# A change to a kernel

A Trainium2 kernel in Tile. Each change is traced through the code before it is run; then its result is given, and at the end why.

## The inputs

From the reference program:

~~~python
D_MODEL = 1024
BATCH = 1
SEQ = 512
DEPTH = 1
HEAD_DIM = 64
RWKV_WIDTH = D_MODEL // 2
MOBA_WIDTH = D_MODEL - RWKV_WIDTH
RWKV_HEADS = RWKV_WIDTH // HEAD_DIM
MOBA_HEADS = MOBA_WIDTH // HEAD_DIM
DECAY_RANK = 32
AAA_RANK = 32
GATE_RANK = 96
GN_EPS = 64e-5
L2_EPS = 1e-12
MOBA_BLOCK = 256
MOBA_TOPK = 3
Q_CHUNK = 128
N_GROUPS = 4
EXPERTS_PER_GROUP = 8
D_EXPERT = 256
EXPERT_TOPK = 2
LN_EPS = 1e-5
DEEPNORM_ALPHA = float((2 * DEPTH) ** 0.25)
DEEPNORM_BETA = float((8 * DEPTH) ** -0.25)
NEG_INF = -1e30
RWKV_SPLITS = (RWKV_WIDTH, RWKV_WIDTH, RWKV_WIDTH, DECAY_RANK, AAA_RANK, GATE_RANK)
MOBA_SPLITS = (MOBA_WIDTH, MOBA_WIDTH, MOBA_WIDTH)
RWKV_COLS = sum(RWKV_SPLITS)
IN_COLS = RWKV_COLS + sum(MOBA_SPLITS)
kernel_name = "rwkv7_moba_hier_moe_deepnorm"
_drawn_inputs = setup_inputs
def setup_inputs(seed: int = 0) -> dict:
    key = jax.random.key(seed)
    ks = jax.random.split(key, 32)
    f32 = jnp.float32
    D = D_MODEL
    nrm = lambda k, shape, s: jax.random.normal(k, shape, f32) * s
    return {
        "x": nrm(ks[0], (BATCH, SEQ, D), 1.0),
        "w_in": nrm(ks[1], (D, IN_COLS), D ** -0.5),
        "mu_shift": jax.random.uniform(ks[2], (RWKV_COLS,), f32),
        "w0": nrm(ks[3], (RWKV_WIDTH,), 0.5),
        "w_lora_up": nrm(ks[4], (DECAY_RANK, RWKV_WIDTH), 0.1 * DECAY_RANK ** -0.5),
        "a0": nrm(ks[5], (RWKV_WIDTH,), 0.1),
        "a_lora_up": nrm(ks[6], (AAA_RANK, RWKV_WIDTH), 0.1 * AAA_RANK ** -0.5),
        "g_lora_up": nrm(ks[7], (GATE_RANK, RWKV_WIDTH), GATE_RANK ** -0.5),
        "k_k": 0.85 + nrm(ks[8], (RWKV_WIDTH,), 0.05),
        "k_a": 1.0 + nrm(ks[9], (RWKV_WIDTH,), 0.05),
        "r_k": nrm(ks[10], (RWKV_HEADS, HEAD_DIM), 0.1),
        "gn_w": 1.0 + nrm(ks[11], (RWKV_WIDTH,), 0.01),
        "gn_b": nrm(ks[12], (RWKV_WIDTH,), 0.01),
        "w_out": nrm(ks[13], (D, D), DEEPNORM_BETA * D ** -0.5),
        "ln1_g": 1.0 + nrm(ks[14], (D,), 0.01),
        "ln1_b": nrm(ks[15], (D,), 0.01),
        "w_group": nrm(ks[16], (D, N_GROUPS), D ** -0.5),
        "b_group": nrm(ks[17], (N_GROUPS,), 0.01),
        "w_expert": nrm(ks[18], (D, N_GROUPS * EXPERTS_PER_GROUP), D ** -0.5),
        "b_expert": nrm(ks[19], (N_GROUPS * EXPERTS_PER_GROUP,), 0.01),
        "w1_exp": nrm(ks[20], (N_GROUPS, EXPERTS_PER_GROUP, D, D_EXPERT), D ** -0.5),
        "w3_exp": nrm(ks[21], (N_GROUPS, EXPERTS_PER_GROUP, D, D_EXPERT), D ** -0.5),
        "w2_exp": nrm(ks[22], (N_GROUPS, EXPERTS_PER_GROUP, D_EXPERT, D), DEEPNORM_BETA * D_EXPERT ** -0.5),
        "ln2_g": 1.0 + nrm(ks[23], (D,), 0.01),
        "ln2_b": nrm(ks[24], (D,), 0.01),
    }
def setup_inputs(seed=0):
    import zlib
    import numpy as np
    out = dict(_drawn_inputs(seed))
    spreads = {}
    factors = {'w_lora_up': 8.0,
     'a0': 3.434,
     'a_lora_up': 4.569,
     'k_k': 8.0,
     'k_a': 3.345,
     'gn_w': 8.0,
     'gn_b': 8.0,
     'ln1_g': 3.723,
     'ln1_b': 3.895,
     'b_group': 8.0,
     'b_expert': 6.824,
     'ln2_g': 5.815,
     'ln2_b': 5.697}
    for name, (base, spread) in spreads.items():
        noise = np.random.default_rng([zlib.crc32(name.encode()), seed]).standard_normal(out[name].shape)
        drawn = base * np.exp(spread * noise) if base else spread * noise
        out[name] = __import__('jax').numpy.asarray(drawn.astype(out[name].dtype))
    for name, factor in factors.items():
        out[name] = (out[name] * factor).astype(out[name].dtype)
    return out
~~~

## The kernel

This version passes the check below.

~~~python
from contextlib import ExitStack
import numpy as np
import concourse.bass as bass
import concourse.tile as tile
from concourse import mybir
from concourse._compat import with_exitstack
F32 = mybir.dt.float32
F32R = mybir.dt.float32r
BF = mybir.dt.bfloat16
I32 = mybir.dt.int32
AF = mybir.ActivationFunctionType
OP = mybir.AluOpType
AX = mybir.AxisListType
ALPHA = float(2.0 ** 0.25)
NEGC = float(np.exp(-0.5))
NE = 32
CAP = 64
BASE = 7416
XW = 2784
EARLY = [
    ("tri", 130), ("bdone", 128), ("i64", 64), ("m16d", 64), ("minc", 64),
    ("mstr", 128), ("m16", 128), ("m32", 128), ("d16", 16), ("bm16", 8), ("hsel", 4),
    ("sel", 15 * 128),
]
LATE = [("ident", 128), ("iota512", 512)]
MID = [("cen", 128), ("qs", 4), ("nsig", 8), ("tie", 8), ("idc", 12), ("iota64", 64), ("tris", 128), ("lim", 7)]
def const_array(which):
    p = np.arange(128)
    h, s = p // 64, p % 64
    c = {}
    tri = np.zeros((128, 2, 65), np.float32)
    for k in range(65):
        for cc in range(2):
            tri[:, cc, k] = (h == cc) * ((s < k).astype(np.float32) - (s < 32).astype(np.float32))
    c["tri"] = tri.reshape(128, 130)
    c["ident"] = np.eye(128)
    same = (h[:, None] == h[None, :]).astype(np.float32)
    c["bdone"] = same
    c["cen"] = np.eye(128) - same / 64.0
    t = np.arange(64)
    c["i64"] = (s[:, None] == t[None, :])
    c["m16d"] = (s[:, None] // 16 == t[None, :] // 16) & (s[:, None] < t[None, :])
    c["minc"] = s[:, None] <= t[None, :]
    c["mstr"] = same * (s[:, None] < s[None, :])
    c["m16"] = same * ((s[:, None] // 32 == s[None, :] // 32) & (s[:, None] % 32 < 16) & (s[None, :] % 32 >= 16))
    c["m32"] = same * ((s[:, None] < 32) & (s[None, :] >= 32))
    c["d16"] = (p[:, None] % 16 == np.arange(16)[None, :])
    c["bm16"] = (p[:, None] // 16 == np.arange(8)[None, :])
    hs = (h[:, None] == np.arange(2)[None, :]).astype(np.float32)
    c["hsel"] = np.concatenate([hs, hs / 64.0], 1)
    sel = np.zeros((128, 15, 128), np.float32)
    for sp in range(15):
        sel[:, sp, :] = p[:, None] == (16 * (p // 16) + sp)[None, :]
    c["sel"] = sel.reshape(128, -1)
    c["iota64"] = np.broadcast_to(np.arange(1, 65), (128, 64))
    c["iota512"] = np.broadcast_to(np.arange(512), (128, 512))
    c["idc"] = np.stack([np.stack([0 * p + i, p, 0 * p + 1], 1) for i in range(4)], 1)
    c["tie"] = np.broadcast_to(8 - np.arange(8), (128, 8))
    c["lim"] = np.broadcast_to(64 * np.arange(1, 8), (128, 7))
    hh = 2.0 ** (2 - np.arange(8))
    c["qs"] = 1.0 / hh[2 * np.arange(4)[None, :] + h[:, None]]
    c["nsig"] = np.broadcast_to(-0.125 * hh, (128, 8))
    c["tris"] = (p[:, None] < p[None, :])
    return np.concatenate([np.asarray(c[n], np.float32).reshape(128, w) for n, w in which], 1)
def bias_array():
    p = np.arange(128)[:, None]
    u = np.arange(512)[None, :] - 384
    return np.where(u > p, np.float32(-8e30), (u - p).astype(np.float32)).astype(np.float32)
PC = {n: i for i, n in enumerate(
    ["muG"] + [f"mu{q}{hp}" for hp in range(4) for q in "KRV"] + ["muA"]
    + [f"{q}{hp}" for q in ("kk", "ka", "rk", "a0", "gw", "gb") for hp in range(4)])}
NPC = len(PC)
class Arena:
    def __init__(self, t, n, off=0):
        self.t = t
        self.free_list = [(off, n)]
        self.used = {}
    def alloc(self, n):
        n = (n + 7) // 8 * 8
        for i, (o, m) in enumerate(self.free_list):
            if m >= n:
                self.free_list[i] = (o + n, m - n)
                if m == n:
                    self.free_list.pop(i)
                self.used[o] = n
                return o
        return None
    def free(self, o):
        n = self.used.pop(o)
        self.free_list.append((o, n))
        self.free_list.sort()
        m = []
        for a, b in self.free_list:
            if m and m[-1][0] + m[-1][1] == a:
                m[-1] = (m[-1][0], m[-1][1] + b)
            else:
                m.append((a, b))
        self.free_list = m
class Buf:
    def __init__(self, n, arenas):
        for a in arenas:
            o = a.alloc(n)
            if o is not None:
                self.A, self.o, self.n = a, o, n
                return
        raise MemoryError(f"{n} words: free {[a.free_list for a in arenas]}")
    @property
    def f(self):
        return self.A.t[:, self.o:self.o + self.n]
    @property
    def g(self):
        return self.f.bitcast(F32)
    @property
    def i(self):
        return self.f.bitcast(I32)
    @property
    def b(self):
        return self.A.t.bitcast(BF)[:, 2 * self.o:2 * (self.o + self.n)]
    def free(self):
        self.A.free(self.o)
def v3(ap, a):
    return ap.rearrange("p (a b) -> p a b", a=a)
def v4(ap, a, b):
    return ap.rearrange("p (a b c) -> p a b c", a=a, b=b)
IOTA = sum(w for n, w in MID[:[n for n, _ in MID].index("iota64")])
LAB, CUR = {}, [""]
@with_exitstack
def layer(ctx: ExitStack, tc: tile.TileContext, xT, xt, wb, wad, pc, wla, al, gl, cst, cst2, cst3, abias, wout,
          lnp, wr, br, wex, out, dbg=None):
    nc = tc.nc
    PE, V, S, P, SP = nc.tensor, nc.vector, nc.scalar, nc.gpsimd, nc.sync
    pool = ctx.enter_context(tc.tile_pool(name="sb", bufs=1))
    pps = ctx.enter_context(tc.tile_pool(name="ps", bufs=1, space=bass.MemoryType.PSUM))
    pdr = ctx.enter_context(tc.tile_pool(name="dr", bufs=1, space=bass.MemoryType.DRAM))
    base = Arena(pool.tile([128, BASE], F32, name="base"), BASE)
    B = [pps.tile([128, 512], F32, name=f"bank{i}") for i in range(8)]
    hdram = pdr.tile([512, 1024], F32, name="hdram")
    rot, serial = {}, {}
    lab = CUR
    def area(tag, dt=F32):
        n = {"a": 4096, "b": 2048, "x": XW}[tag[0]]
        k = serial[tag] = serial.get(tag, 0) + 1
        return Arena(pool.tile([128, n], dt, name=f"{tag}_{k}", tag=tag, bufs=1), n)
    def bank(ids):
        k = rot.get(ids, 0)
        rot[ids] = k + 1
        return B[ids[k % len(ids)]]
    def T(n, *where):
        return Buf(n, where or (base,))
    def note(ins):
        LAB[ins.ins.name] = lab[0]
        return ins
    def mm(o, l, r, start=True, stop=True):
        return note(PE.matmul(o, l, r, start=start, stop=stop, skip_group_check=True))
    def tp(o, i):
        return note(PE.transpose(o, i, late("ident")))
    def bc(ap, n):
        return ap[:, None, :].to_broadcast([128, n, ap.shape[1]])
    def rsqrt(y, x, t):
        V.tensor_scalar(t.bitcast(I32), x.bitcast(I32), 1, None, op0=OP.logical_shift_right)
        V.tensor_scalar(y.bitcast(I32), t.bitcast(I32), -1.0, float(0x5F3759DF), op0=OP.mult, op1=OP.add)
        for _ in range(3):
            V.tensor_tensor(t, y, y, op=OP.mult)
            V.scalar_tensor_tensor(t, t, -0.5, x, op0=OP.mult, op1=OP.mult)
            V.scalar_tensor_tensor(y, t, 1.5, y, op0=OP.add, op1=OP.mult)
    CE, CL, CM = (sum(w for _, w in q) for q in (EARLY, LATE, MID))
    HB = T(4096)
    Cl = T(CL)
    IDX, GT, NX, SUM, SML = T(32), T(16), T(8), T(8), T(48)
    Gl, SG = T(512), T(512)
    PCt, OM, HA, Cm = T(NPC), T(14), T(8), T(CM)
    H0 = Arena(base.t, 2048, HB.o)
    yo = [HB.f[:, 2048 + 512 * j:2560 + 512 * j] for j in range(4)]
    hb = v3(HB.f, 4)
    idf, idi = IDX.f[:, 0:16], IDX.i[:, 16:32]
    A = {i: area(f"a{i}", F32R if i < 2 else F32) for i in range(7)}
    BB = {i: area(f"b{i}", F32R if i < 2 else F32) for i in range(7)}
    XA = area("x")
    xraw = T(4096, A[3])
    xh, xl = T(4096, A[0]), T(4096, A[1])
    xr3 = v3(xraw.f, 8)
    Wad = T(256)
    SP.dma_start(Wad.f, wad)
    for q in range(4):
        SP.dma_start(xraw.f[:, q * 1024:(q + 1) * 1024], xT[:, q * 1024:(q + 1) * 1024])
    SP.dma_start(PCt.f, pc)
    order = [0, 1, 2, 3, 4, 5, 6] + [13, 14, 15, 16, 17, 18] + [7, 8, 9] + list(range(19, 25)) + [10, 11, 12]
    wseq = [wb[k] for k in order] + [wout[k] for k in range(8)]
    raws = [T(1024, BB[2]) for _ in range(2)]
    wsets = [(T(1024, BB[r]), T(1024, BB[r])) for r in range(2)]
    nload = [0]
    def load_w():
        k = nload[0]
        if k < len(wseq):
            SP.dma_start(raws[k % 2].f, wseq[k])
            nload[0] += 1
    load_w()
    Ce = T(CE, XA)
    offs = {}
    for which, buf in ((EARLY, Ce), (LATE, Cl), (MID, Cm)):
        o = 0
        for n, w in which:
            offs[n] = (buf, o, w)
            o += w
    def cc(n):
        buf, o, w = offs[n]
        return buf.f[:, o:o + w]
    late = cc
    DW, AD, Wla, Al = (T(512, A[2]) for _ in range(4))
    SP.dma_start(Wla.f[0:33], wla)
    SP.dma_start(Al.f, al)
    load_w()
    SP.dma_start(Ce.f, cst)
    SP.dma_start(Cl.f, cst2)
    SP.dma_start(Cm.f, cst3)
    SP.dma_start(Gl.f[0:96], gl)
    V.tensor_scalar(OM.f, PCt.f[:, 0:14], -1.0, 1.0, op0=OP.mult, op1=OP.add)
    def pcol(n):
        return PCt.f[:, PC[n]:PC[n] + 1]
    def omc(n):
        return OM.f[:, PC[n]:PC[n] + 1]
    V.tensor_scalar(HA.f[:, 0:4], PCt.f[:, PC["a00"]:PC["a00"] + 4], 0.5, None, op0=OP.mult)
    V.tensor_scalar(HA.f[:, 4:8], PCt.f[:, PC["ka0"]:PC["ka0"] + 4], 0.5, None, op0=OP.mult)
    PB = (0, 1)
    LB = (2, 3)
    lab[0] = "ad"
    psad = bank(LB)
    for k in range(8):
        g = k // 2
        mm(psad[32 * g:32 * g + 32, :], Wad.f[:, 32 * k:32 * k + 32], xr3[:, k, :], start=(k % 2 == 0), stop=(k % 2 == 1))
    for q in range(8):
        s = slice(q * 512, (q + 1) * 512)
        S.activation(xh.f[:, s], xraw.f[:, s], AF.Copy)
        V.tensor_tensor(xl.f[:, s], xraw.f[:, s], xh.g[:, s], op=OP.subtract)
    def shift_evac(ps, o, col):
        S.activation(o, ps, AF.Copy, scale=omc(col))
        V.scalar_tensor_tensor(o[:, 1:], ps[:, 0:511], pcol(col), o[:, 1:], op0=OP.mult, op1=OP.add)
    shift_evac(psad, AD.f, "muA")
    Wad.free()
    xh3, xl3 = v3(xh.f, 8), v3(xl.f, 8)
    nsplit = [0]
    def split_w(sets=None):
        k = nsplit[0]
        nsplit[0] += 1
        hi, lo = (sets or wsets)[k % 2]
        raw = raws[k % 2]
        S.activation(hi.f, raw.f, AF.Copy)
        P.tensor_tensor(lo.f, raw.f, hi.g, op=OP.subtract)
        load_w()
        return hi, lo
    def proj(ps):
        hi, lo = split_w()
        h3, l3 = v3(hi.f, 8), v3(lo.f, 8)
        for k in range(8):
            mm(ps, h3[:, k, :], xh3[:, k, :], start=(k == 0), stop=False)
            mm(ps, h3[:, k, :], xl3[:, k, :], start=False, stop=False)
            mm(ps, l3[:, k, :], xh3[:, k, :], start=False, stop=(k == 7))
    lab[0] = "G0"
    psg = bank(PB)
    proj(psg)
    G0 = T(512, A[4])
    shift_evac(psg, G0.f, "muG")
    S.activation(DW.f[0:32], G0.f[96:128], AF.Tanh)
    P.memset(DW.f[32:33], 1.0)
    S.activation(SG.f[0:96], G0.f[0:96], AF.Tanh, scale=0.5)
    P.tensor_scalar(SG.f[0:96], SG.f[0:96], 0.5, 0.5, op0=OP.mult, op1=OP.add)
    G0.free()
    xraw.free()
    st = {}
    fac = T(32)
    smls = [T(8), T(8)]
    CH = [(T(128), T(128)) for _ in range(2)]
    AX_ = {0: A[4], 1: BB[4], 2: A[4], 3: BB[4]}
    QK = [(T(512, A[5]), T(512, A[5])) for _ in range(4)]
    vt = T(2048, BB[6])
    def feat(hp):
        lab[0] = f"feat{hp}"
        d = st[hp] = {}
        c8 = lambda t: v3(t, 8)
        k, kks, kkn, k2, sig = (T(512, A[3]) for _ in range(5))
        E, Ei = T(520, A[3]), T(520, A[3])
        th = T(512, A[2])
        AR, BKt = d["AR"], d["BK"] = T(1024, AX_[hp]), T(1024, AX_[hp])
        Vt, bv = d["V"], d["bv"] = T(512, A[4]), T(512, A[4])
        sig3 = v3(sig.f, 4)
        ar = c8(AR.f)
        E3, Ei3 = v3(E.f, 8), v3(Ei.f, 8)
        ps = bank(LB)
        for i in range(4):
            mm(ps[:, 128 * i:128 * i + 128], DW.f[0:33, 128 * i:128 * i + 128], Wla.f[0:33, 128 * hp:128 * hp + 128])
        S.activation(sig.f, ps, AF.Tanh, scale=0.5)
        P.tensor_scalar(sig.f, sig.f, 0.5, 0.5, op0=OP.mult, op1=OP.add)
        ps = bank(LB)
        mm(ps, Al.f[:, 128 * hp:128 * hp + 128], AD.f)
        S.activation(th.f, ps, AF.Tanh, bias=HA.f[:, hp:hp + 1], scale=0.5)
        ps = bank(PB)
        proj(ps)
        shift_evac(ps, k.f, f"muK{hp}")
        S.activation(kks.f, k.f, AF.Square, scale=pcol(f"kk{hp}"))
        pn = bank(LB)
        for i in range(4):
            mm(pn[:, 2 * i:2 * i + 2], kks.f[:, 128 * i:128 * i + 128], cc("hsel")[:, 0:2], start=(i == 0))
        nx = T(24)
        V.tensor_scalar(nx.f[:, 0:8], pn[:, 0:8], 1e-24, None, op0=OP.max)
        rsqrt(nx.f[:, 8:16], nx.f[:, 0:8], nx.f[:, 16:24])
        pi = bank(LB)
        for i in range(4):
            for h in range(2):
                mm(pi[64 * h:64 * h + 64, 128 * i:128 * i + 128],
                   nx.f[:, 8 + 2 * i + h:9 + 2 * i + h].to_broadcast([128, 64]), late("ident"), start=(i == 0))
        nx.free()
        V.scalar_tensor_tensor(kkn.f, k.f, pcol(f"kk{hp}"), pi, op0=OP.mult, op1=OP.mult)
        for q in range(2):
            pe = bank(LB)
            for i in range(2):
                mm(pe[:, 130 * i:130 * i + 130], sig3[:, 2 * q + i, :], cc("tri"))
            S.activation(E.f[:, 260 * q:260 * q + 260], pe[:, 0:260], AF.Exp, scale=-NEGC)
            S.activation(Ei.f[:, 260 * q:260 * q + 260], pe[:, 0:260], AF.Exp, scale=NEGC)
        V.scalar_tensor_tensor(ar[:, :, 0:64], c8(kkn.f), -1.0, E3[:, :, 0:64], op0=OP.mult, op1=OP.mult)
        V.scalar_tensor_tensor(kkn.f, th.f, 1.0, kkn.f, op0=OP.add, op1=OP.mult)
        P.tensor_scalar(k2.f, th.f, -1.0, HA.f[:, 4 + hp:5 + hp], op0=OP.add, op1=OP.mult)
        V.scalar_tensor_tensor(k2.f, k2.f, 1.0, k.f, op0=OP.add, op1=OP.mult)
        V.scalar_tensor_tensor(c8(BKt.f[:, 0:512]), c8(kkn.f), 0.5, Ei3[:, :, 1:65], op0=OP.mult, op1=OP.mult)
        P.tensor_tensor(c8(BKt.f[:, 512:1024]), c8(k2.f), Ei3[:, :, 1:65], op=OP.mult)
        V.tensor_tensor(fac.f[:, 8 * hp:8 * hp + 7], E3[:, 0:7, 64], Ei3[:, 1:8, 0], op=OP.mult)
        ps = bank(PB)
        proj(ps)
        r = kks
        shift_evac(ps, r.f, f"muR{hp}")
        P.tensor_tensor(ar[:, :, 64:128], c8(r.f), E3[:, :, 1:65], op=OP.mult)
        V.scalar_tensor_tensor(r.f, r.f, pcol(f"rk{hp}"), k2.f, op0=OP.mult, op1=OP.mult)
        ps = bank(PB)
        proj(ps)
        shift_evac(ps, Vt.f, f"muV{hp}")
        pn = bank(LB)
        mm(pn, cc("bdone"), r.f)
        V.tensor_tensor(bv.f, pn, Vt.f, op=OP.mult)
        P.tensor_scalar(bv.f, bv.f, pcol(f"gb{hp}"), None, op0=OP.add)
        for t in (k, kks, kkn, k2, E, Ei, sig, th):
            t.free()
    def attn_qk(m):
        lab[0] = f"qk{m}"
        ps = bank(PB)
        proj(ps)
        S.activation(QK[m][0].f, ps, AF.Copy, scale=cc("qs")[:, m:m + 1])
        ps = bank(PB)
        proj(ps)
        V.tensor_copy(QK[m][1].f, ps)
        ps = bank(PB)
        proj(ps)
        vf = T(512, A[2])
        S.activation(vf.f, ps, AF.Copy)
        pt = bank(LB)
        for j in range(4):
            tp(pt[:, 128 * j:128 * j + 128], vf.f[:, 128 * j:128 * j + 128])
        S.activation(v3(vt.f, 4)[:, :, 128 * m:128 * m + 128], v3(pt, 4), AF.Copy)
        vf.free()
    def attn(i):
        n = 128 * (i + 1)
        po = B[1]
        for m in range(4):
            lab[0] = f"att{i}"
            q, k = QK[m]
            sml = smls[m % 2].f
            mx, nm, sm, ri = (sml[:, 2 * j:2 * j + 2] for j in range(4))
            scs = SC[m % 2]
            for h in range(2):
                hs = slice(64 * h, 64 * h + 64)
                ps = B[2 + h]
                mm(ps[:, 0:n], q.f[hs, 128 * i:128 * i + 128], k.f[hs, 0:n])
                V.tensor_tensor_reduce(scs[h].f[:, 0:n], ps[:, 0:n], DT.f[:, 512 - n:512], 1.0, -3e38,
                                       op0=OP.add, op1=OP.max, accum_out=mx[:, h:h + 1])
            V.tensor_tensor(nm, mx, cc("nsig")[:, 2 * m:2 * m + 2], op=OP.mult)
            for h in range(2):
                S.activation(scs[h].f[:, 0:n], scs[h].f[:, 0:n], AF.Exp, bias=nm[:, h:h + 1],
                             scale=0.125 * 2.0 ** (2 - 2 * m - h), accum_out=sm[:, h:h + 1])
            V.reciprocal(ri, sm)
            for h in range(2):
                P.tensor_scalar(scs[h].f[:, 0:n], scs[h].f[:, 0:n], ri[:, h:h + 1], None, op0=OP.mult)
                pp = B[0]
                for j in range(i + 1):
                    tp(pp[:, 128 * j:128 * j + 128], scs[h].f[:, 128 * j:128 * j + 128])
                S.activation(PT[h].f[:, 0:n], pp[:, 0:n], AF.Copy)
            for j in range(i + 1):
                for h in range(2):
                    mm(po[64 * h:64 * h + 64, 128 * m:128 * m + 128],
                       v3(vt.f, 4)[:, j, 128 * m + 64 * h:128 * m + 64 * h + 64], PT[h].f[:, 128 * j:128 * j + 128],
                       start=(j == 0 and m == 0), stop=(j == i))
        y_h, y_l = YB[i % 2]
        S.activation(y_h.f, po, AF.Copy)
        V.tensor_tensor(y_l.f, po, y_h.g, op=OP.subtract)
    def pre(hp, W, RB):
        lab[0] = f"pre{hp}"
        d = st[hp]
        AR, Vt = v3(d["AR"].f, 8), v3(d["V"].f, 8)
        BD = [T(1024, *W) for _ in range(2)]
        bd = [v3(t.f, 8) for t in BD]
        for w in range(2):
            P.memset(bd[w][0:64, :, 64:128], 0.0)
            P.memset(bd[w][64:128, :, 0:64], 0.0)
            src = v3(d["BK"].f[:, 512 * w:512 * w + 512], 8)
            for h in range(2):
                q = slice(64 * h, 64 * h + 64)
                S.activation(bd[w][q, :, q], src[q], AF.Copy)
        T16, T32, RB_, KB_, VB, RH = (T(1024, *W) for _ in range(6))
        AkT = T(1024, *W)
        t16, t32, arb, ark, vb, rh, akt = (v3(t.f, 8) for t in (T16, T32, RB_, KB_, VB, RH, AkT))
        Tc, z, zt = T(128, *W), T(128, *W), T(128, *W)
        tc3, z3, zt3 = (v3(t.f, 8) for t in (Tc, z, zt))
        pr = T(256, *W)
        P.memset(vb[0:64, :, 64:128], 0.0)
        P.memset(vb[64:128, :, 0:64], 0.0)
        for g in range(2):
            cs = slice(4 * g, 4 * g + 4)
            pa, pk = bank(RB), bank(RB)
            pa4, pk4 = v3(pa, 4), v3(pk, 4)
            for c in range(4):
                mm(pa4[:, c, :], bd[0][:, 4 * g + c, :], AR[:, 4 * g + c, :])
            for c in range(4):
                mm(pk4[:, c, :], bd[1][:, 4 * g + c, :], AR[:, 4 * g + c, :])
            V.tensor_tensor(v3(pr.f, 4), pa4[:, :, 0:64], bc(cc("m16d"), 4), op=OP.mult)
            V.tensor_reduce(tc3[:, cs, :], pr.f.rearrange("p (c q t) -> p c t q", c=4, q=4), axis=AX.X, op=OP.add)
            for dst, src, m in ((t16, pa4, "m16"), (t32, pa4, "m32"), (akt, pk4, "mstr")):
                V.tensor_tensor(dst[:, cs, :].rearrange("p c (h t) -> p c h t", h=2),
                                src[:, :, None, 0:64].to_broadcast([128, 4, 2, 64]),
                                cc(m).rearrange("p (h t) -> p h t", h=2)[:, None].to_broadcast([128, 4, 2, 64]),
                                op=OP.mult)
            V.tensor_tensor(arb[:, cs, 0:64], pa4[:, :, 64:128], bc(cc("minc"), 4), op=OP.mult)
            V.tensor_tensor(ark[:, cs, 0:64], pk4[:, :, 64:128], bc(cc("minc"), 4), op=OP.mult)
        V.tensor_copy(z3, bc(cc("d16"), 8))
        sel = v3(cc("sel"), 15)
        for s in range(15):
            if s % 4 == 0:
                psl = bank(RB)
            o = v3(psl, 4)[:, s % 4, :]
            mm(o, sel[:, s, :], Tc.f)
            o3 = v3(o, 8)
            V.tensor_tensor(zt3[:, :, s + 1:], o3[:, :, s + 1:], z3[:, :, s:s + 1].to_broadcast([128, 8, 15 - s]), op=OP.mult)
            V.tensor_tensor(z3[:, :, s + 1:], z3[:, :, s + 1:], zt3[:, :, s + 1:], op=OP.add)
        for g in range(2):
            cs = slice(4 * g, 4 * g + 4)
            for src, dst in ((bd[0], arb), (bd[1], ark)):
                pt = bank(RB)
                for c in range(4):
                    tp(v3(pt, 4)[:, c, :], src[:, 4 * g + c, :])
                S.activation(dst[0:64, cs, 64:128], v3(pt, 4)[0:64, :, 0:64], AF.Copy)
                V.tensor_copy(dst[64:128, cs, 64:128], v3(pt, 4)[64:128, :, 64:128])
            for wh in range(2):
                pt = bank(RB)
                for c in range(4):
                    src = AR[:, 4 * g + c, 0:64] if wh == 0 else Vt[:, 4 * g + c, :]
                    tp(v3(pt, 4)[0:64, c, :], src)
                pt4 = v3(pt, 4)
                if wh == 0:
                    S.activation(rh[0:64, cs, 0:64], pt4[0:64, :, 0:64], AF.Copy)
                    V.tensor_copy(rh[64:128, cs, 0:64], pt4[0:64, :, 64:128])
                else:
                    S.activation(vb[0:64, cs, 0:64], pt4[0:64, :, 0:64], AF.Copy)
                    V.tensor_copy(vb[64:128, cs, 64:128], pt4[0:64, :, 64:128])
            pv = bank(RB)
            for c in range(4):
                mm(v3(pv, 4)[:, c, :], akt[:, 4 * g + c, :], vb[:, 4 * g + c, :])
            S.activation(rh[0:64, cs, 64:128], v3(pv, 4)[0:64, :, 0:64], AF.Copy)
            V.tensor_copy(rh[64:128, cs, 64:128], v3(pv, 4)[64:128, :, 64:128])
        for t in (AkT, pr, zt, Tc, *BD):
            t.free()
        qg, oh = AR, v3(d["BK"].f, 8)
        bufs, G = [], []
        for g in range(2):
            cs = slice(4 * g, 4 * g + 4)
            Z, X, Y, WB = T(512, *W), T(512, *W), T(512, *W), T(1024, *W)
            bufs += [Z, X, Y, WB]
            P.tensor_tensor(Z.f.rearrange("p (c q t) -> p c q t", c=4, q=8),
                            z3[:, cs, None, :].to_broadcast([128, 4, 8, 16]),
                            cc("bm16")[:, None, :, None].to_broadcast([128, 4, 8, 16]), op=OP.mult)
            wb5 = WB.f.rearrange("p (c w h j) -> p c w h j", c=4, w=2, h=2)
            P.memset(wb5[0:64, :, :, 1, :], 0.0)
            P.memset(wb5[64:128, :, :, 0, :], 0.0)
            G.append((g, cs, Z, X, Y, v3(Z.f, 4), v3(X.f, 4), v3(Y.f, 4), wb5, v4(WB.f, 4, 2)))
        def both(banks, work, evac):
            for g, cs, Z, X, Y, z4, x4, y4, wb5, w4 in G:
                ps = B[RB[banks[g]]]
                for c in range(4):
                    work(v3(ps, 4)[:, c, :], c, 4 * g + c, z4[:, c, :], x4[:, c, :], y4[:, c, :])
                evac(ps, g, Z, X, Y)
        def copy(g, o, i):
            if g == 0:
                S.activation(o, i, AF.Copy)
            else:
                V.tensor_copy(o, i)
        both((0, 1), lambda o, c, k, z, x, y: tp(o, z), lambda ps, g, Z, X, Y: copy(g, X.f, ps))
        both((2, 0), lambda o, c, k, z, x, y: mm(o, t16[:, k, :], x), lambda ps, g, Z, X, Y: copy(g, Y.f, ps))
        both((1, 2), lambda o, c, k, z, x, y: mm(o, y, z),
             lambda ps, g, Z, X, Y: V.tensor_tensor(Z.f, ps, Z.f, op=OP.add))
        both((0, 1), lambda o, c, k, z, x, y: mm(o, z, rh[:, k, :], start=(c == 0), stop=False),
             lambda ps, g, Z, X, Y: copy(g, X.f, ps))
        both((2, 2), lambda o, c, k, z, x, y: mm(o, t32[:, k, :], x), lambda ps, g, Z, X, Y: copy(g, Y.f, ps))
        both((0, 1), lambda o, c, k, z, x, y: mm(o, z, y, start=False), lambda *a: None)
        for g, cs, Z, X, Y, z4, x4, y4, wb5, w4 in G:
            p14 = B[RB[g]].rearrange("p (c w j) -> p c w j", c=4, w=2)
            S.activation(wb5[0:64, :, :, 0, :], p14[0:64], AF.Copy)
            V.tensor_copy(wb5[64:128, :, :, 1, :], p14[64:128])
        for g, cs, Z, X, Y, z4, x4, y4, wb5, w4 in G:
            pq, po = (B[RB[2]], B[RB[0]]) if g == 0 else (B[RB[1]], B[RB[2]])
            for c in range(4):
                mm(v3(pq, 4)[:, c, :], w4[:, c, 0, :], arb[:, 4 * g + c, :])
            for c in range(4):
                mm(v3(po, 4)[:, c, :], w4[:, c, 1, :], arb[:, 4 * g + c, :], stop=False)
                mm(v3(po, 4)[:, c, :], vb[:, 4 * g + c, :], ark[:, 4 * g + c, :], start=False)
            V.tensor_tensor(qg[:, cs, 64:128], v3(pq, 4)[:, :, 0:64], AR[:, cs, 64:128], op=OP.add)
            V.tensor_tensor(qg[:, cs, 0:64], v3(pq, 4)[:, :, 64:128], bc(cc("i64"), 4), op=OP.add)
            S.activation(oh[:, cs, :], v3(po, 4), AF.Copy)
        for t in bufs + [z, T16, T32, RB_, KB_, VB, RH]:
            t.free()
        d["V"].free()
    def chain(hp, cb):
        lab[0] = f"chain{hp}"
        d = st[hp]
        qg, oh = v3(d["AR"].f, 8), v3(d["BK"].f, 8)
        Y = yo[hp]
        ST, SB_ = CH[hp % 2]
        P.memset(SB_.f, 0.0)
        P.tensor_copy(Y[:, 0:64], oh[:, 0, 0:64])
        for h in range(2):
            q = slice(64 * h, 64 * h + 64)
            P.tensor_copy(SB_.f[q, q], oh[q, 0, 64:128])
        for c in range(1, 8):
            ps = bank(cb)
            tp(ps[:, 128:256], SB_.f)
            S.activation(ST.f, ps[:, 128:256], AF.Copy, scale=fac.f[:, 8 * hp + c - 1:8 * hp + c])
            mm(ps[:, 0:128], ST.f, qg[:, c, :])
            if c < 7:
                for h in range(2):
                    q = slice(64 * h, 64 * h + 64)
                    V.tensor_tensor(SB_.f[q, q], ps[q, 0:64], oh[q, c, 64:128], op=OP.add)
            V.tensor_tensor(Y[:, 64 * c:64 * c + 64], ps[:, 64:128], oh[:, c, 0:64], op=OP.add)
        for t in (d["AR"], d["BK"]):
            t.free()
    def gnorm(hp, GB):
        lab[0] = f"gn{hp}"
        d = st[hp]
        Y = yo[hp]
        yc, sq = T(512, A[4], BB[4]), T(512, A[4], BB[4])
        pcn = bank(GB)
        mm(pcn, cc("cen"), Y)
        S.activation(sq.f, pcn, AF.Square)
        S.activation(yc.f, pcn, AF.Copy)
        pv = bank(GB)
        for i in range(4):
            mm(pv[:, 2 * i:2 * i + 2], sq.f[:, 128 * i:128 * i + 128], cc("hsel")[:, 2:4], start=(i == 0))
        nx = T(24)
        V.tensor_scalar(nx.f[:, 0:8], pv[:, 0:8], 64e-5, None, op0=OP.add)
        rsqrt(nx.f[:, 8:16], nx.f[:, 0:8], nx.f[:, 16:24])
        pi = bank(GB)
        for i in range(4):
            for h in range(2):
                mm(pi[64 * h:64 * h + 64, 128 * i:128 * i + 128],
                   nx.f[:, 8 + 2 * i + h:9 + 2 * i + h].to_broadcast([128, 64]), late("ident"), start=(i == 0))
        nx.free()
        V.scalar_tensor_tensor(yc.f, yc.f, pcol(f"gw{hp}"), pi, op0=OP.mult, op1=OP.mult)
        P.tensor_tensor(yc.f, yc.f, d["bv"].f, op=OP.add)
        pg = bank(GB)
        mm(pg, Gl.f[0:96, 128 * hp:128 * hp + 128], SG.f[0:96])
        V.tensor_tensor(Y, yc.f, pg, op=OP.mult)
        for t in (yc, sq, d["bv"]):
            t.free()
    RB = (4, 5, 6)
    CB_, GB = (7,), LB
    W = (A[6], BB[3], BB[5], H0, A[2])
    feat(0)
    pre(0, W, RB)
    chain(0, CB_)
    for j in range(1, 4):
        if j > 1:
            attn_qk(2 * j - 4)
            attn_qk(2 * j - 3)
        feat(j)
        gnorm(j - 1, GB)
        pre(j, W, RB)
        chain(j, CB_)
    for t in (DW, AD, Wla, Al):
        t.free()
    SC = [[T(512, A[3]) for _ in range(2)] for _ in range(2)]
    PT = [T(512, A[3]) for _ in range(2)]
    DT = T(512, A[3])
    SP.dma_start(DT.f, abias)
    A[2] = area("a2", F32R)
    YB = [(T(512, A[2]), T(512, A[2])) for _ in range(2)]
    attn(3)
    attn(2)
    gnorm(3, (6, 7))
    LNP = T(2048, BB[3])
    for j in range(2):
        SP.dma_start(LNP.f[:, 1024 * j:1024 * j + 1024], lnp[j:j + 1, :].to_broadcast([128, 1024]))
    P.tensor_scalar(LNP.f[:, 0:1024], LNP.f[:, 0:1024], -0.125, None, op0=OP.mult)
    lab[0] = "split"
    for t in (xh, xl, *wsets[0], *wsets[1]):
        t.free()
    yh, yl = ([T(512, BB[0], BB[1]) for _ in range(4)] for _ in range(2))
    WO = [(T(1024, A[0], A[1]), T(1024, A[0], A[1])) for _ in range(4)]
    def split_o(f):
        w = WO[f]
        split_w([w, w])
    for f in range(4):
        split_o(f)
        S.activation(yh[f].f, yo[f], AF.Copy)
        V.tensor_tensor(yl[f].f, yo[f], yh[f].g, op=OP.subtract)
    for i in range(4):
        SP.dma_start(hb[:, i, :], xt[:, 1024 * i:1024 * i + 1024])
    def oproj(ps, fs, yy, ns):
        for f in fs:
            y_h, y_l = yy(f)
            first, last = f == fs[0], f == fs[-1]
            mm(ps, y_h, WO[f][0].f[:, ns], start=first, stop=False)
            mm(ps, y_h, WO[f][1].f[:, ns], start=False, stop=False)
            mm(ps, y_l, WO[f][0].f[:, ns], start=False, stop=last)
    lab[0] = "opa"
    for i in range(4):
        for n in range(2):
            ps = bank((4, 5))
            ns = slice(512 * n, 512 * n + 512)
            oproj(ps, range(4), lambda f: (yh[f].f[:, 128 * i:128 * i + 128], yl[f].f[:, 128 * i:128 * i + 128]), ns)
            V.scalar_tensor_tensor(hb[:, i, ns], hb[:, i, ns], ALPHA, ps, op0=OP.mult, op1=OP.add)
    A[6], A[4] = area("a6", F32R), area("a4", F32R)
    WO += [(T(1024, A[6], A[4]), T(1024, A[6], A[4])) for _ in range(4)]
    for f in range(4, 8):
        split_o(f)
    for t in (Ce, Gl, SG, fac, *CH[0], *CH[1]):
        t.free()
    GA = [T(1024)]
    P.memset(GA[0].f, 0.0)
    SA, SB = [0, 1, 3, 5, 2, 4, 6], [4, 0, 1, 3, 2, 5]
    wa_, wb_ = {}, {}
    def load_a(e, ids):
        wa_[e] = area(f"a{ids[e % len(ids)]}").t
        lab[0] = f"La{e}"
        SP.dma_start(wa_[e], wex[e, :, 0:4096])
    def load_b(e, ids, eng=SP):
        wb_[e] = area(f"b{ids[e % len(ids)]}").t
        lab[0] = f"Lb{e}"
        return eng.dma_start(wb_[e], wex[e, :, 4096:6144])
    for e in range(2):
        load_a(e, SA)
        load_b(e, SB)
    load_a(2, SA)
    WR, BR, CBt = T(288), T(36), T(128)
    SP.dma_start(WR.f, wr)
    SP.dma_start(BR.f, br[0:1, :].to_broadcast([128, 36]))
    onesb, trisb = CBt.b[:, 0:128], CBt.b[:, 128:256]
    P.memset(onesb, 1.0)
    P.tensor_copy(trisb, late("tris"))
    Mb = T(64)
    mb = v3(Mb.b, 4)
    SMs = [T(400, BB[5]), T(400, BB[5])]
    HTr, rrs = T(1024, BB[5]), [T(80, BB[5]) for _ in range(2)]
    BB[2] = area("b2")
    OHt, LT = [T(256, BB[2]) for _ in range(2)], T(1024, BB[2])
    so = [0, 0]
    def small(n):
        o = so[0]
        so[0] += n
        return SMs[so[1]].f[:, o:o + n]
    def lnorm(src, dst, g, b, sums=None, tmp=None):
        x, y, t = small(4), small(4), small(4)
        if sums is None:
            mv, stt = small(2), small(12)
            for n in range(2):
                V.bn_stats(stt[:, 6 * n:6 * n + 6], src[:, 512 * n:512 * n + 512])
            V.bn_aggr(mv, stt)
            mean = mv[:, 0:1]
            V.tensor_scalar(x[:, 0:1], mv[:, 1:2], 1e-5, None, op0=OP.add)
        else:
            mv = small(4)
            mean, neg, var = mv[:, 0:1], mv[:, 1:2], mv[:, 2:3]
            V.tensor_scalar(neg, sums[:, 0:1], sums[:, 1:2], -1.0 / 1024, op0=OP.add, op1=OP.mult)
            S.activation(tmp, src, AF.Square, bias=neg, accum_out=var)
            V.tensor_scalar(mean, neg, -1.0, None, op0=OP.mult)
            V.tensor_scalar(x[:, 0:1], var, 1.0 / 1024, 1e-5, op0=OP.mult, op1=OP.add)
        V.tensor_scalar(y[:, 0:1].bitcast(I32), x[:, 0:1].bitcast(I32), -0.5, float(0x5F3759DF), op0=OP.mult, op1=OP.add)
        P.tensor_scalar(x[:, 1:2], x[:, 0:1], 0.25, None, op0=OP.mult)
        P.tensor_scalar(x[:, 2:3], x[:, 0:1], 0.0625, None, op0=OP.mult)
        for q in range(3):
            y0, t0 = y[:, q:q + 1], t[:, q:q + 1]
            V.tensor_scalar(t0, y0, y0, x[:, q:q + 1], op0=OP.mult, op1=OP.mult)
            V.scalar_tensor_tensor(y[:, q + 1:q + 2], t0, -3.0, y0, op0=OP.add, op1=OP.mult)
        for n in range(2):
            ns = slice(512 * n, 512 * n + 512)
            if sums is not None and n == 1:
                V.tensor_tensor(mv[:, 3:4], neg, y[:, 3:4], op=OP.mult)
                S.activation(dst[:, ns], src[:, ns], AF.Identity, bias=mv[:, 3:4], scale=y[:, 3:4])
                V.tensor_tensor(dst[:, ns], dst[:, ns], g[:, ns], op=OP.mult)
                P.tensor_tensor(dst[:, ns], dst[:, ns], b[:, ns], op=OP.add)
            else:
                V.scalar_tensor_tensor(dst[:, ns], src[:, ns], mean, g[:, ns], op0=OP.subtract, op1=OP.mult)
                V.scalar_tensor_tensor(dst[:, ns], dst[:, ns], y[:, 3:4], b[:, ns], op0=OP.mult, op1=OP.add)
    tab = B[7]
    tie = late("tie")
    rdram = pdr.tile([128, 320], F32, name="rdram")
    def slots_of(i, rr, buf, iota):
        oh_ = buf.b
        V.tensor_tensor(v3(oh_, 8), iota[:, None, :].to_broadcast([128, 8, 64]),
                        rr[:, 0:8, None].to_broadcast([128, 8, 64]), op=OP.is_equal)
        rt = v4(rr.bitcast(BF)[:, 16:160], 4, 4)
        for q in range(4):
            mm(v3(tab[:, 36 * q:36 * q + 36], 4), oh_[:, 128 * q:128 * q + 128], rt[:, :, q, :],
               start=(i == 3 and q == 0), stop=(i == 0))
    def read_table(TB):
        lab[0] = "table"
        V.tensor_copy(TB.f.rearrange("p (g q j) -> p q g j", g=4, q=4), tab[:, 0:144].rearrange("p (q g j) -> p q g j", q=4, g=4))
        tb4 = v4(TB.f, 16, 3)
        V.scalar_tensor_tensor(idf, tb4[:, :, 0, 0], 128.0, tb4[:, :, 0, 1], op0=OP.mult, op1=OP.add)
        V.scalar_tensor_tensor(idf, tb4[:, :, 0, 2], -4096.0, idf, op0=OP.mult, op1=OP.add)
        V.tensor_scalar(idf, idf, 4096.0, None, op0=OP.add)
        V.tensor_copy(idi, idf)
        for e in range(2):
            q = slice(64 * e, 64 * e + 64)
            V.tensor_reduce(GT.f[q], tb4[q, :, 1 + e, :], axis=AX.X, op=OP.add)
    def route(i):
        so[:] = [0, i % 2]
        lab[0] = f"wo{i}"
        y_h, y_l = (v3(t.f, 4) for t in YB[i % 2])
        for n in range(2):
            ps = bank((4, 5))
            ns = slice(512 * n, 512 * n + 512)
            oproj(ps, range(4, 8), lambda f: (y_h[:, f - 4, :], y_l[:, f - 4, :]), ns)
            V.scalar_tensor_tensor(hb[:, i, ns], hb[:, i, ns], 1.0, ps, op0=OP.mult, op1=OP.add,
                                   accum_out=SUM.f[:, 2 * i + n:2 * i + n + 1])
        h = hb[:, i, :]
        lnorm(h, h, LNP.f[:, 0:1024], LNP.f[:, 1024:2048], SUM.f[:, 2 * i:2 * i + 2] if i else None, LT.f)
        S.dma_start(hdram[128 * i:128 * i + 128, :], h)
        lab[0] = f"route{i}"
        HT = HTr
        for n in range(2):
            pt = B[6] if i or n == 0 else B[0]
            for k in range(4):
                tp(v3(pt, 4)[:, k, :], h[:, 512 * n + 128 * k:512 * n + 128 * k + 128])
            S.activation(HT.f[:, 512 * n:512 * n + 512], pt, AF.Copy)
        pl = bank((6,))
        for k in range(8):
            mm(pl[:, 0:36], v3(HT.f, 8)[:, k, :], v3(WR.f, 8)[:, k, :], start=(k == 0), stop=(k == 7))
        lg = small(36)
        V.tensor_tensor(lg, pl[:, 0:36], BR.f, op=OP.add)
        def first(src, n):
            m, o = small(1), small(n)
            V.tensor_reduce(m, src, axis=AX.X, op=OP.max)
            V.scalar_tensor_tensor(o, src, m, tie[:, 0:n], op0=OP.is_equal, op1=OP.mult)
            m2 = small(1)
            V.tensor_reduce(m2, o, axis=AX.X, op=OP.max)
            V.tensor_scalar(o, o, m2, None, op0=OP.is_equal)
            return m, o
        gm, og = first(lg[:, 0:4], 4)
        ngm, gs, ex4 = small(1), small(1), small(4)
        V.tensor_scalar(ngm, gm, -1.0, None, op0=OP.mult)
        S.activation(ex4, lg[:, 0:4], AF.Exp, bias=ngm, accum_out=gs)
        V.reciprocal(gs, gs)
        pr = small(32)
        og48 = og[:, :, None].to_broadcast([128, 4, 8])
        V.tensor_tensor(v3(pr, 4), v3(lg[:, 4:36], 4), og48, op=OP.mult)
        le = small(8)
        V.tensor_reduce(le, pr.rearrange("p (g e) -> p e g", g=4), axis=AX.X, op=OP.add)
        m1, o1 = first(le, 8)
        le2 = small(8)
        V.scalar_tensor_tensor(le2, o1, -1e30, le, op0=OP.mult, op1=OP.add)
        _, o2 = first(le2, 8)
        V.tensor_tensor(o1, o1, o2, op=OP.add)
        nm1, es, ex8 = small(1), small(1), small(8)
        V.tensor_scalar(nm1, m1, -1.0, None, op0=OP.mult)
        S.activation(ex8, le, AF.Exp, bias=nm1)
        V.tensor_tensor(ex8, ex8, o1, op=OP.mult)
        V.tensor_reduce(es, ex8, axis=AX.X, op=OP.add)
        V.reciprocal(es, es)
        V.tensor_scalar(ex8, ex8, es, gs, op0=OP.mult, op1=OP.mult)
        V.tensor_tensor(v3(mb[:, i, :], 4), og48, o1[:, None, :].to_broadcast([128, 4, 8]), op=OP.mult)
        g32 = small(32)
        V.tensor_tensor(v3(g32, 4), og48, ex8[:, None, :].to_broadcast([128, 4, 8]), op=OP.mult)
        prk = bank((6,))
        for j in range(3, i, -1):
            mm(prk[:, 0:32], onesb, mb[:, j, :], start=(j == 3), stop=False)
        mm(prk[:, 0:32], trisb, mb[:, i, :], start=(i == 3))
        rr = rrs[i % 2]
        r1, r8 = small(32), rr.f[:, 0:8]
        V.scalar_tensor_tensor(r1, prk[:, 0:32], 1.0, mb[:, i, :], op0=OP.add, op1=OP.mult)
        V.tensor_reduce(r8, r1.rearrange("p (g e) -> p e g", g=4), axis=AX.X, op=OP.add)
        rt = v4(rr.b[:, 16:160], 16, 3)
        P.tensor_tensor(rt[:, :, 0, :].rearrange("p (g q) j -> p g q j", g=4),
                        og[:, :, None, None].to_broadcast([128, 4, 4, 3]),
                        cc("idc")[:, None, None, 3 * i:3 * i + 3].to_broadcast([128, 4, 4, 3]), op=OP.mult)
        gg = v3(g32, 16)
        for q in range(3):
            P.tensor_copy(rt[:, :, 1:3, q], gg)
            if q < 2:
                P.tensor_tensor(gg, gg, rt[:, :, 1:3, q], op=OP.subtract)
        S.dma_start(rdram[:, 80 * i:80 * i + 80], rr.f)
        slots_of(i, rr.f, OHt[i % 2], late("iota64"))
    route(3)
    attn(1)
    route(2)
    attn(0)
    route(1)
    route(0)
    cnt = bank((6,))
    for j in range(4):
        mm(cnt[:, 0:32], onesb, mb[:, j, :], start=(j == 0), stop=(j == 3))
    so[:] = [0, 0]
    mc, over = small(1), small(8)
    V.tensor_reduce(mc, cnt[:, 0:32], axis=AX.X, op=OP.max)
    V.tensor_scalar(over[:, 0:7], late("lim"), mc, None, op0=OP.is_lt)
    V.tensor_reduce(mc, over[:, 0:7], axis=AX.X, op=OP.add)
    V.tensor_copy(NX.i[:, 0:1], mc)
    TB = T(144)
    read_table(TB)
    TB.free()
    for e in range(3, 7):
        load_a(e, SA)
    load_b(2, SB)
    load_b(3, SB)
    for t in (WR, BR, Mb, CBt, Cm, PCt, OM, HA, *smls):
        t.free()
    BB[6] = area("b6")
    GA += [T(1024, BB[6]) for _ in range(2)]
    for g in GA[1:]:
        P.memset(g.f, 0.0)
    HT, hd, hdT = T(1024), T(256), T(256)
    XA = area("x", F32R)
    YH, YL, OT = [T(512, XA) for _ in range(2)], [T(512, XA) for _ in range(2)], T(512, XA)
    def gather(p):
        lab[0] = f"g{p}"
        return P.indirect_dma_start(out=GA[p % 3].f, out_offset=None, in_=hdram,
                             in_offset=bass.IndirectOffsetOnAxis(ap=idi[:, p:p + 1], axis=0),
                             bounds_check=511, oob_is_err=False)
    def experts(sa, sb, ready):
        na, nb = len(sa), len(sb)
        if not ready:
            for e in range(na):
                load_a(e, sa)
                if e < nb:
                    load_b(e, sb)
        def rows(p):
            lab[0] = f"moe{p}"
            for n in range(2):
                pt = bank((1, 2))
                for k in range(4):
                    tp(v3(pt, 4)[:, k, :], GA[p % 3].f[:, 512 * n + 128 * k:512 * n + 128 * k + 128])
                S.activation(HT.f[:, 512 * n:512 * n + 512], pt, AF.Copy)
        def combine(p):
            lab[0] = f"cb_{p}"
            for i in range(4):
                for n in range(2):
                    ns = slice(512 * n, 512 * n + 512)
                    pc_ = bank((6, 7))
                    mm(pc_, OT.f[:, 128 * i:128 * i + 128], YH[n].f, stop=False)
                    mm(pc_, OT.f[:, 128 * i:128 * i + 128], YL[n].f, start=False)
                    V.scalar_tensor_tensor(hb[:, i, ns], hb[:, i, ns], ALPHA if ready and p == 0 else 1.0, pc_,
                                           op0=OP.mult, op1=OP.add,
                                           accum_out=SUM.f[:, 2 * i + n:2 * i + n + 1] if p == 15 else None)
        gather(0)
        g1 = gather(1)
        if ready:
            for e in (4, 5):
                tc.add_manual_dep(load_b(e, SB, P).ins, g1.ins.name, mybir.DependencyInfo(
                    mybir.DependencyClass.NoSync, mybir.DependencyReason.DATA), reason="rows first")
        gather(2)
        rows(0)
        gather(3)
        for p in range(16):
            lab[0] = f"h13_{p}"
            ph = B[0]
            ht = v3(HT.f, 8)
            for k in range(8):
                for e in range(2):
                    mm(ph[64 * e:64 * e + 64, :], ht[:, k, 64 * e:64 * e + 64],
                       wa_[2 * p + e][:, 512 * k:512 * k + 512], start=(k == 0), stop=(k == 7))
            if ready and p == 13:
                L2.append(area(f"a{SA[4]}"))
                G2 = T(2048, L2[0])
                for j in range(2):
                    SP.dma_start(G2.f[:, 1024 * j:1024 * j + 1024], lnp[2 + j:3 + j, :].to_broadcast([128, 1024]))
                P.tensor_scalar(G2.f[:, 0:1024], G2.f[:, 0:1024], -0.125, None, op0=OP.mult)
                L2.append(G2)
            for e in range(2 * p + na, min(2 * p + na + 2, NE)):
                load_a(e, sa)
            S.activation(hd.f, ph[:, 0:256], AF.Silu)
            V.scalar_tensor_tensor(hd.f, ph[:, 256:512], GT.f[:, p:p + 1], hd.f, op0=OP.mult, op1=OP.mult)
            if p > 0:
                combine(p - 1)
            lab[0] = f"y_{p}"
            V.tensor_scalar(OT.f, late("iota512"), idf[:, p:p + 1], None, op0=OP.is_equal)
            pt = B[3]
            for f in range(2):
                tp(pt[:, 128 * f:128 * f + 128], hd.f[:, 128 * f:128 * f + 128])
            S.activation(hdT.f, pt[:, 0:256], AF.Copy)
            for n in range(2):
                if n == 1 and p + 1 < 16:
                    rows(p + 1)
                    if p + 4 < 16:
                        gather(p + 4)
                    lab[0] = f"y_{p}"
                py = bank((4, 5))
                for f in range(2):
                    for e in range(2):
                        mm(py[64 * e:64 * e + 64, :], hdT.f[:, 128 * f + 64 * e:128 * f + 64 * e + 64],
                           wb_[2 * p + e][:, 1024 * f + 512 * n:1024 * f + 512 * n + 512],
                           start=(f == 0), stop=(f == 1))
                S.activation(YH[n].f, py, AF.Copy)
                V.tensor_tensor(YL[n].f, py, YH[n].g, op=OP.subtract)
            for e in range(2 * p + nb, min(2 * p + nb + 2, NE)):
                load_b(e, sb)
        combine(15)
    def finish():
        for i in range(4):
            lab[0] = f"ln{i}"
            so[:] = [24 * (i % 2), 0]
            o = o2[i % 2]
            lnorm(hb[:, i, :], o.f, G2.f[:, 0:1024], G2.f[:, 1024:2048], SUM.f[:, 2 * i:2 * i + 2], o.f)
            SP.dma_start(out[128 * i:128 * i + 128, :], o.f)
    SMs = [SML]
    L2 = []
    experts(SA, SB, True)
    G2, o2 = L2[1], [T(1024, L2[0]) for _ in range(2)]
    finish()
    _, (nv,) = nc.values_load_multi_w_load_instructions(NX.i[0:1, 0:1], min_val=0, max_val=7)
    with tc.For_i(0, nv, 1):
        L6 = area(f"b{SB[0]}")
        RQ, OHB, IO = T(320, L6), T(256, L6), T(64, L6)
        SP.dma_start(RQ.f, rdram)
        SP.dma_start(IO.f, cst3[:, IOTA:IOTA + 64])
        rq = v3(RQ.f, 4)
        V.tensor_scalar(rq[:, :, 0:8], rq[:, :, 0:8], -float(CAP), None, op0=OP.add)
        SP.dma_start(rdram, RQ.f)
        for i in range(3, -1, -1):
            slots_of(i, rq[:, i, :], OHB, IO.f)
        read_table(T(144, L6))
        experts(SA[:4] + SA[5:], SB, False)
        finish()
def prep(i):
    a = lambda n: np.asarray(i[n])
    x = a("x")[0]
    w = a("w_in")
    blk = lambda c: w[:, c].reshape(8, 128, -1).transpose(1, 0, 2).reshape(128, -1)
    ar = np.arange
    cols = [np.concatenate([ar(1600, 1696), ar(1536, 1568)])]
    for hp in range(4):
        cols += [ar(512 + 128 * hp, 640 + 128 * hp), ar(128 * hp, 128 * hp + 128), ar(1024 + 128 * hp, 1152 + 128 * hp)]
    for m in range(4):
        cols += [ar(128 * m + c, 128 * m + c + 128) for c in (1696, 2208, 2720)]
    mu = a("mu_shift")
    d = {}
    d["xT"] = x.T.reshape(8, 128, 512).transpose(1, 0, 2).reshape(128, 4096)
    d["xt"] = x.reshape(4, 128, 1024).transpose(1, 0, 2).reshape(128, 4096)
    d["wb"] = np.stack([blk(c) for c in cols])
    d["wad"] = blk(ar(1568, 1600))
    pc = np.zeros((128, NPC), np.float32)
    pc[:, PC["muG"]] = mu[cols[0]]
    pc[:, PC["muA"]] = np.tile(mu[1568:1600], 4)
    for hp in range(4):
        s = slice(128 * hp, 128 * hp + 128)
        for j, q in enumerate("KRV"):
            pc[:, PC[f"mu{q}{hp}"]] = mu[cols[1 + 3 * hp + j]]
        for q, n in (("kk", "k_k"), ("ka", "k_a"), ("rk", "r_k"), ("a0", "a0"), ("gw", "gn_w"), ("gb", "gn_b")):
            pc[:, PC[f"{q}{hp}"]] = a(n).reshape(-1)[s]
    d["pc"] = pc
    d["wla"] = np.concatenate([a("w_lora_up"), a("w0")[None]])
    d["al"] = np.tile(a("a_lora_up"), (4, 1))
    d["gl"] = a("g_lora_up")
    d["cst"] = const_array(EARLY)
    d["cst2"] = const_array(LATE)
    d["cst3"] = const_array(MID)
    d["abias"] = bias_array()
    d["wout"] = a("w_out").reshape(8, 128, 1024)
    d["lnp"] = np.stack([a(n) for n in ("ln1_g", "ln1_b", "ln2_g", "ln2_b")])
    d["wr"] = np.concatenate([a("w_group"), a("w_expert")], 1).reshape(8, 128, 36).transpose(1, 0, 2).reshape(128, 288)
    d["br"] = np.concatenate([a("b_group"), a("b_expert")])[None]
    w1, w3, w2 = (a(n).reshape((32,) + a(n).shape[2:]) for n in ("w1_exp", "w3_exp", "w2_exp"))
    w13 = np.concatenate([w1, w3], 2).reshape(32, 8, 128, 512).transpose(0, 2, 1, 3).reshape(32, 128, 4096)
    d["wex"] = np.concatenate([w13, w2.reshape(32, 2, 128, 1024).transpose(0, 2, 1, 3).reshape(32, 128, 2048)], 2)
    return {k: np.ascontiguousarray(v) for k, v in d.items()}
def kernel(**inputs):
    import concourse.bacc as _bacc
    from concourse.bass_utils import run_bass_kernel_spmd as _run
    nc = _bacc.Bacc("TRN2", target_bir_lowering=False, num_devices=1)
    arrays, args = {}, []
    for name, v in prep(inputs).items():
        arrays[f"in_{name}"] = v
        args.append(nc.dram_tensor(f"in_{name}", v.shape, mybir.dt.from_np(v.dtype), kind="ExternalInput").ap())
    args.append(nc.dram_tensor("out_0", (512, 1024), F32, kind="ExternalOutput").ap())
    with tile.TileContext(nc) as tc:
        layer(tc, *args)
    r = _run(nc, [arrays], core_ids=[0])
    return r.results[0]["out_0"].reshape(1, 512, 1024)
~~~

## The check

Each version is built for the chip and then run in the instruction-level simulator with its race detector on. The run must end, and the outputs must be finite and agree with the reference within bounds. A version can fail by a data race, a semaphore race, a deadlock, NaN or inf, wrong values, a read of memory that it has not written, or a refusal by the build. The simulator fills memory that was never written with NaN and refuses most reads of bytes that still belong to an earlier tile. Tile gives a tile its slot at its first write; tiles of one tag take their slots in the order in which the code first writes them, while other ready work may be reordered; a deadlock over slots is found when the kernel is built. The race detector takes semaphore waits and drains, with what follows from them, as order. Queue order serves between TensorE's matmuls and transposes, except in the row-tile case below; on another engine it does not order a compute instruction's write after an earlier compute instruction's read, whatever the distance. It also counts as data races, when nothing orders them, two engines on one PSUM bank and 32-partition quadrant, reads included; two matmuls from different row tiles of one tiling mode into one bank and quadrant; and two Pool instructions in which different Q7 cores both read or both write the same 16 partitions, the cores being counted from each operand's start partition. A wait on an engine's compute instruction covers its earlier compute instructions. Most reads of SBUF or PSUM bytes last written under another tensor's name are refused, padding included.

## Change 1, to the kernel above

~~~diff
--- before.py
+++ after.py
@@ -831,8 +831,9 @@
     def experts(sa, sb, ready):
         na, nb = len(sa), len(sb)
         if not ready:
-            for e in range(na):
-                load_a(e, sa)
+            for e in range(max(na, nb)):
+                if e < na:
+                    load_a(e, sa)
                 if e < nb:
                     load_b(e, sb)
         def rows(p):
@@ -907,16 +908,17 @@
                 load_b(e, sb)
         combine(15)
     def finish():
+        L3 = area(f"a{SA[5]}")
         for i in range(4):
             lab[0] = f"ln{i}"
             so[:] = [24 * (i % 2), 0]
-            o = o2[i % 2]
+            o = T(1024, L3)
             lnorm(hb[:, i, :], o.f, G2.f[:, 0:1024], G2.f[:, 1024:2048], SUM.f[:, 2 * i:2 * i + 2], o.f)
             SP.dma_start(out[128 * i:128 * i + 128, :], o.f)
     SMs = [SML]
     L2 = []
     experts(SA, SB, True)
-    G2, o2 = L2[1], [T(1024, L2[0]) for _ in range(2)]
+    G2 = L2[1]
     finish()
     _, (nv,) = nc.values_load_multi_w_load_instructions(NX.i[0:1, 0:1], min_val=0, max_val=7)
     with tc.For_i(0, nv, 1):
@@ -930,7 +932,7 @@
         for i in range(3, -1, -1):
             slots_of(i, rq[:, i, :], OHB, IO.f)
         read_table(T(144, L6))
-        experts(SA[:4] + SA[5:], SB, False)
+        experts(SA[:4] + SA[6:], SB, False)
         finish()
 def prep(i):
     a = lambda n: np.asarray(i[n])
~~~

### Trace

1. Hunks.
   - Hunk 1, `experts`, `not ready`: `for e in range(max(na, nb))` with `if e < na`. It touches tags a* and b* and the order of SP loads.
   - Hunk 2, `finish`: a new `L3 = area(f"a{SA[5]}")`, and `o = T(1024, L3)` replaces `o2[i % 2]`.
   - Hunk 3: `G2 = L2[1]`; the two 1024-word buffers inside `L2[0]` go.
   - Hunk 4: the loop's list becomes `SA[:4] + SA[6:]`.

2. Lists. `SA = [0, 1, 3, 5, 2, 4, 6]`, so SA[4] is a2 and SA[5] is a4. The loop list was [0,1,3,5,4,6] with na=6; it is now [0,1,3,5,6] with na=5. SB has nb=6. The tag dropped from the loop is a4, the one `finish` now takes. a2 stays out of the loop, and G2 lives there.

3. Initial loop loads. With na=5, would the old `range(na)` have lost b5? `range(max(5, 6))` runs e=0..5: A loads for 0..4, B loads for 0..5. The trip then issues `load_b` over 2p+6 and 2p+7, so B covers 0..5, 6..7, and so on up to 31. No B expert is lost.

4. A loads inside the trip: `range(2*p + na, min(2*p + na + 2, NE))`.
   - p=0: e=5 and 6, on tags sa[0]=a0 and sa[1]=a1. These held experts 0 and 1, which `h13_0` has just read in the lines above.
   - p=1 reads 2 and 3, from the initial loads; p=2 reads 4 (initial) and 5 (p=0).
   - p=7: e=19 and 20, on sa[4] and sa[0], held by 14 and 15, which trip 7 reads.
   - p=13: range(31, 32) gives 31, on sa[1], held by 26.
   - p=14: range(33, 32) is empty.
   
   Trip 15 reads 30 (loaded at p=12) and 31. Every expert is loaded once, before its reader in code.

5. Can the shorter ring deadlock? SP order at the start of the loop is RQ, IO, the rdram write, then a0, b4, and so on. The b4 load waits for L6's release, whose readers are `slots_of` and `read_table`; those need only the RQ and IO loads, which precede it. Afterwards a5 and a6 wait for `h13_0`, which needs experts 0 and 1 and `gather(0)`, all earlier. B6 and B7 wait for `y_0`. Each wait points backwards.

6. First `finish`, slot of a4. In the ready pass na=7, so a4 carries e=5, 12, 19 and 26. The last load is e=26, read in `h13_13`. L3's first write is the Square activation of `lnorm`, after `combine(15)` supplies the sums in SUM. The slot's earlier holder is finished by trip 13, and nothing on a4 is first written after e=26 and before L3. The slot is free with no cycle.

7. Space. `area` for an a tag gives 4096 words; four T(1024) take offsets 0, 1024, 2048 and 3072, exactly full, and `Arena.alloc` accepts `m == n`. L2[0] now holds only G2's 2048. No tag is added and a4 is already 4096 words of 4 bytes, so SBUF does not grow. `area` is called anew in each `finish`, so the loop's trace does not find the first L3 exhausted.

8. Who writes o before it is read? `S.activation(tmp, src, AF.Square, ...)` with tmp=o.f covers all 1024 columns. Half 0 is then overwritten by `V.scalar_tensor_tensor` from src, and half 1 by the Identity activation. The out DMA reads only those results, under L3's own name. dtype is F32, as the default of `area`, and ScalarE, VectorE and Pool may all use SBUF.

9. Does the removed buffer reuse take a needed wait with it? Formerly o at i+2 waited for the DMA of i. Distinct buffers have no overlap, so that wait has no object. The small columns, `so[:] = [24 * (i % 2), 0]`, are still shared between i and i+2: 12+4=16 words of 24. Their write-after-read pairs, V writing neg against S reading it as bias, are on SML itself, and Tile tracks them by that tile. The order stands without o.

10. The loop's `finish`. L3 takes a4; no loop load uses a4, and the first L3's readers are the out DMAs before the loop. A second iteration reuses the slot behind the back edge barrier. G2 in a2 is written once before the loop and is no longer neighboured by writes to L2. hb is not altered by `finish`, so accumulation continues correctly. Rewriting `out` is DRAM ordering on a tracked tensor, one row block per i.

11. Weighing. No fault has been found. The riskiest new access is the Square write into a4 in `finish`; expert 26's reads in `h13_13` close it for the first call, and the removal of SA[5] from the loop list closes it for the second. The forecast is a pass.

Verdict before the run: it passes the check (chance of passing: 94 in 100).

### Result

The version passed the check.

## Why change 1 passed

A near version deadlocked:

~~~text
DeadlockException: Deadlock detected!
Tile b5_3_3582 (needed by I-3583, InstDMACopy from kernel.py::641) is waiting for a slot of tag 'b5' of pool 'sb' (bufs=1); all of that tag's slots are held by b5_2_3353.
Tile b2_5_3817 (needed by I-3818, InstDMACopy from kernel.py::641) is waiting for a slot of tag 'b2' of pool 'sb' (bufs=1); all of that tag's slots are held by b2_4_3580.
Tile b4_5_3896 (needed by I-3897, InstDMACopy from kernel.py::641) is waiting for a slot of tag 'b4' of pool 'sb' (bufs=1); all of that tag's slots are held by b4_4_3659.
[cut]
~~~

From that version to this one:

~~~diff
--- before.py
+++ after.py
@@ -832,6 +832,7 @@
         na, nb = len(sa), len(sb)
         if not ready:
-            for e in range(na):
-                load_a(e, sa)
+            for e in range(max(na, nb)):
+                if e < na:
+                    load_a(e, sa)
                 if e < nb:
                     load_b(e, sb)
~~~

The easiest break is hunk 1. The passing pair is `for e in range(max(na, nb))` with `if e < na:` guarding `load_a`. In the loop's call `na` is 5 and `nb` is 6, so the prologue loads A experts 0 to 4 and B experts 0 to 5. The trips then load B from `2 * p + nb`, which starts at 6.

The near version's `range(na)` stops at e=4, so `load_b(5, sb)` is never issued. `wb_[5]` would then still name the ready pass's tile, and the loop's `y_2`, reading `wb_[2 * p + e]`, would be a late reader of it.

The message fits. SB[5] is 5, so the tag is b5; `b5_1` is the early `BB[5]`, `b5_2` is expert 5, and `b5_3` is expert 11. `b5_3_3582` waits while `b5_2_3353` holds the only slot: it cannot be released before a read in the later loop, and that loop comes after the ready pass that needs expert 11. The b2 tile (expert 16 behind 10) and the b4 tile (18 behind 12) are likely stalled behind it.

The deciding rule comes from the message: one slot per tag (`bufs=1`), held until release. That release follows a tile's accessors is the rule in Tile.

On a chip. No chip run of this version is shown, and a pass in the simulator leaves that open.

The trace in hindsight. Step 3 decided it: it recounted B experts 0 to 5 and then 6 upward. It named the lost b5 without following it to the stale `wb_[5]` and the held slot.

Step 10 is false in "the first L3's readers are the out DMAs": `lnorm` also reads `dst` on VectorE, in `V.scalar_tensor_tensor` and `V.tensor_tensor`, and on Pool, in `P.tensor_tensor`. Those also come before the loop.

Step 5 is false in naming only `slots_of` and `read_table` as L6's readers, and in saying that they need only the RQ and IO loads. The `V.tensor_scalar` that adds `-float(CAP)` and the DMA `SP.dma_start(rdram, RQ.f)` also read L6 through RQ, and `slots_of` needs that addition too. Both stand before the b4 load in the code, so the waits still point backwards.

Step 9 treats SML as a tile. It is `T(48)`, a slice of the tile `base`, and that tile is the one tracked.

The pass settles steps 5 and 6: the shorter A ring and the `finish` buffers find slots without a cycle in this build.

To carry over. When a change makes one tag ring shorter than another in a shared load prologue, check that every index of the longer ring is still loaded in that call. A skipped load leaves a dictionary entry naming an earlier pass's tile, whose single slot then stays held.
